# A change to a kernel

A Trainium2 kernel in Tile for eight cores. Each change is traced through the code before it is run; then its result is given, and at the end why.

## The inputs

From the reference program:

~~~python
D_MODEL = 2048
BATCH = 1
SEQ = 256
DEPTH = 1
CHUNK = 64
HEAD_DIM = 64
D_SSD = D_MODEL
D_RWKV = D_MODEL
D_MIX = D_SSD + D_RWKV
SSD_HEADS = D_SSD // HEAD_DIM
SSD_GROUPS = 4
SSD_HPG = SSD_HEADS // SSD_GROUPS
SSD_STATE = 128
CONV_WIDTH = 4
D_XBC = D_SSD + 2 * SSD_GROUPS * SSD_STATE
RWKV_HEADS = D_RWKV // HEAD_DIM
DECAY_LORA = 96
AAA_LORA = 96
GATE_LORA = 256
D_RWKV_IN = 3 * D_RWKV + DECAY_LORA + AAA_LORA + GATE_LORA
D_IN = D_SSD + D_XBC + SSD_HEADS + D_RWKV_IN
D_FF = -(-8 * D_MODEL // (3 * 256)) * 256
RMS_EPS = 1e-6
GATED_NORM_EPS = 1e-5
GN_EPS = 64e-5
kernel_name = "hymba_style_ssd_rwkv7_hybrid_block"
_first_inputs = setup_float32
_narrow_inputs = setup_float32
~~~

The reference program's inputs, by name, type and shape, before any split over the cores:

~~~text
x: bfloat16 [1, 256, 2048]
norm1_g: bfloat16 [1, 2048]
w_in: bfloat16 [1, 2048, 11744]
ssd_conv_w: bfloat16 [1, 4, 3072]
ssd_conv_b: bfloat16 [1, 3072]
ssd_dt_bias: bfloat16 [1, 32]
ssd_A_log: bfloat16 [1, 32]
ssd_D: bfloat16 [1, 32]
ssd_norm_g: bfloat16 [1, 2048]
rwkv_mu: bfloat16 [1, 6592]
rwkv_w0: bfloat16 [1, 2048]
rwkv_w2: bfloat16 [1, 96, 2048]
rwkv_a0: bfloat16 [1, 2048]
rwkv_a2: bfloat16 [1, 96, 2048]
rwkv_g2: bfloat16 [1, 256, 2048]
rwkv_k_k: bfloat16 [1, 2048]
rwkv_k_a: bfloat16 [1, 2048]
rwkv_r_k: bfloat16 [1, 2048]
rwkv_gn_w: bfloat16 [1, 2048]
rwkv_gn_b: bfloat16 [1, 2048]
w_out: bfloat16 [1, 4096, 2048]
norm2_g: bfloat16 [1, 2048]
w_gate: bfloat16 [1, 2048, 5632]
w_up: bfloat16 [1, 2048, 5632]
w_down: bfloat16 [1, 5632, 2048]
norm_f_g: bfloat16 [2048]
~~~

## The kernel

This version passes the check below. Parts that the changes do not touch are left out, as marked.

~~~python
import numpy as np
import ml_dtypes
import concourse.bass as bass
import concourse.tile as tile
from concourse import mybir
F32 = mybir.dt.float32
BF = mybir.dt.bfloat16
AF = mybir.ActivationFunctionType
OP = mybir.AluOpType
AX = mybir.AxisListType
GROUPS = [list(range(8))]
ALL8 = ("core_a", "core_b", "hbm")
D = 2048
O_Z, O_XS, O_B, O_C, O_DT = 0, 2048, 4096, 4608, 5120
O_R = 5152
O_K, O_V, O_L = O_R + 2048, O_R + 4096, O_R + 6144
DC = 0.6065306597126334
PR_G1, PR_MU, PR_MUL = 0, 8, 11
PR_W0, PR_A0, PR_KK, PR_KA, PR_RK, PR_CBX, PR_CWX, PR_CBB, PR_CWB, PR_SNG = 0, 1, 2, 3, 4, 5, 6, 10, 11, 15
def input_shard_spec():
    s8 = (None, ALL8)
    return {
        "ssd_dt_bias": s8, "ssd_A_log": s8, "ssd_D": s8, "ssd_norm_g": s8,
        "rwkv_w0": s8, "rwkv_a0": s8, "rwkv_k_k": s8, "rwkv_k_a": s8, "rwkv_r_k": s8,
        "rwkv_gn_w": s8, "rwkv_gn_b": s8,
        "rwkv_w2": (None, None, ALL8), "rwkv_a2": (None, None, ALL8), "rwkv_g2": (None, None, ALL8),
        "w_gate": (None, None, ALL8), "w_up": (None, None, ALL8), "w_down": (None, ALL8, None),
    }
# ... lines 29 to 31 left out
    def add(name, a):
        off[name] = (sum(c.shape[1] for c in cols), a.shape[1])
        cols.append(a.astype(np.float32))
# ... lines 35 to 45 left out
    for cg in range(8):
# ... lines 47 to 51 left out
def kernel(tc, ins, outs):
    nc = tc.nc
    out = outs[0]
    V, S, G, T, SP = nc.vector, nc.scalar, nc.gpsimd, nc.tensor, nc.sync
# ... lines 56 to 65 left out
    with ExitStack() as es:
# ... lines 67 to 74 left out
        def psA(name, shape=(128, 512), dt=F32):
            return pA.tile(list(shape), dt, name=name, tag="a")
        def psB(name, shape=(128, 512), dt=F32):
            return pB.tile(list(shape), dt, name=name, tag="b")
        def st(name, shape, dt=BF):
            return wp.tile(list(shape), dt, name=name)
        def st0(name, shape, dt=BF):
            return p0.tile(list(shape), dt, name=name)
        def stt(tag, name, shape, dt=BF, bufs=2):
            return wp.tile(list(shape), dt, name=name, tag=tag, bufs=bufs)
        def wtile(name, shape, off, dt=BF):
            return wt.tile(list(shape), dt, name=name, offset=off)
        O_WL, O_X, O_XT = 49152, 49152 + 2304, 49152 + 2304 + 8192
        O_LOR, O_CS = O_XT + 8192, O_XT + 12288
        def after(a, b):
            tc.add_manual_dep(a.ins, b.ins.name, mybir.DependencyInfo(mybir.DependencyClass.Sync, mybir.DependencyReason.DATA), reason="pace")
# ... lines 91 to 104 left out
        S.dma_start(out=cst[:, 0:130], in_=c_dram[:, 0:130])
        S.dma_start(out=prow[PR_G1:PR_G1 + 8, :], in_=ins["norm1_g"][0, :].rearrange("(r c) -> r c", c=256))
        def C(name):
            o, n = coff[name]
            return cst[:, o:o + n]
        ident = C("ident")
# ... lines 111 to 120 left out
        def wload(name, base):
            t = wtile(name, [128, 16, 256], len(wreg) * 8192)
            wreg[name] = t
            ds = []
            for q in range(2):
                ds.append(SP.dma_start(out=t[:, q * 8:(q + 1) * 8, :], in_=w_in[:, q * 8:(q + 1) * 8, bass.ds(pid * 256 + base, 256)]))
            return t, ds
        wK, _ = wload("wK", O_K)
        wR, _ = wload("wR", O_R)
        G.dma_start(out=small[64:68, 0:1], in_=ins["ssd_dt_bias"][0, :].unsqueeze(1))
        G.dma_start(out=small[64:68, 1:2], in_=ins["ssd_A_log"][0, :].unsqueeze(1))
# ... lines 132 to 150 left out
        V.memset(nh[:], -0.5)
        def rsqrt(dst, src, scale, eps, n):
            V.tensor_scalar(dst, src, scale, eps, op0=OP.mult, op1=OP.add)
            return G.tensor_tensor(dst, dst, nh[:, 0:n], op=OP.pow)
        junk = st0("junk", [128, 256])
# ... lines 156 to 160 left out
        HD = D // 2
        S.activation(xj[:, 0:HD], x_sb[:, 0, 0:HD], AF.Square, accum_out=ss[:, 0, 0:1])
        V.tensor_tensor_reduce(out=xj[:, HD:D], in0=x_sb[:, 0, HD:], in1=x_sb[:, 0, HD:], scale=1.0, scalar=0.0,
                               op0=OP.mult, op1=OP.add, accum_out=ss[:, 0, 1:2])
# ... lines 165 to 167 left out
        def gset(dst, val):
            after(G.memset(dst, val), pow0)
# ... lines 170 to 176 left out
        for tt in range(2):
# ... lines 178 to 198 left out
        def proj(ps, w, c0, m=128, ks=range(16)):
            for k in ks:
                T.matmul(ps[0:m, :], w[:, k, c0:c0 + m], xT[:, k, :], start=(k == 0), stop=(k == 15))
        def shift_gen(name, w, row, r, pss=None):
            a = stt("sha", name + "_a", [128, 2, 256])
            b = stt("shb", name + "_b", [128, 2, 257])
# ... lines 205 to 220 left out
        for tt, b in ((0, 0), (0, 1), (1, 0), (0, 2), (1, 1), (1, 2)):
# ... lines 222 to 231 left out
        with tc.collective(replica_groups=GROUPS, shared_outs=[lor[:]], sems=1, stream="lora") as cc:
            (sem,) = cc.sems
            inc = cc.remote_dma_broadcast_einops(lor[:], lo[:], remote_sem=sem, repeat="R p f -> S p R f")
            cc.wait_inc(sem, inc, acquire=[lor[:]])
        dtt = st("dtt", [128, 256], F32)
        gset(dtt[:], 0.0)
        V.tensor_copy(dtt[64:68, :], psL[64:68, :])
        kk0 = st("k0", [128, 2, 256])
        for _ in shift_gen("k0", wK, 1, kk0, psK):
# ... lines 241 to 248 left out
        def P(i, r):
            return pc[:, i, r:r + 1]
# ... lines 251 to 264 left out
        for tt in range(2):
# ... lines 266 to 275 left out
        late = []
        def ld(dst, src, paced=None):
            d = SP.dma_start(out=dst, in_=src)
            late.append(d)
            after(d, lo_done)
            return d
# ... lines 282 to 286 left out
        wX, _ = wload("wX", O_XS)
        c32 = st0("c32", [128, 384], F32)
        ld(c32[:], f_dram[:, :])
        def rowb(name, src):
            t = st(name, [128, 256])
            ld(t[:], src.partition_broadcast(128))
            return t
# ... lines 294 to 304 left out
        xo = st0("xo", [128, 2, 256])
        ld(xo[:], x[0].rearrange("(a t) c -> a t c", a=2)[:, bass.ds(pid * 16, 16), :].rearrange("a i (cg c) -> (i cg) a c", cg=8))
        nrow = st0("nrow", [128, 512])
# ... lines 308 to 310 left out
        n2f = st0("n2f", [128, 512])
        n2, nf = n2f[:, 0:256], n2f[:, 256:512]
        big = list(zd)
        def ldb(dst, src):
            d = SP.dma_start(out=dst, in_=src)
            after(d, big[-2])
            big.append(d)
        wO = st0("wO", [128, 4, D])
# ... lines 319 to 324 left out
        wGU = []
        def load_ffn():
            for q in range(2):
                for j, w in enumerate((wg, wu)):
                    t = wtile("wF%d%d" % (q, j), [128, 8, 704], (q * 2 + j) * 11264)
                    wGU.append(t)
                    for s in range(2):
                        ldb(t[:, s * 4:s * 4 + 4, :], w[:, q * 8 + s * 4:q * 8 + s * 4 + 4, :])
            wD.extend(wtile("wD%d" % j, [128, D], O_XT + (j - 4) * 4096) for j in (4, 5))
            G.memset(wD[5][64:128, :], 0.0)
            for j in range(6):
                n = 128 if j < 5 else 64
                ldb(wD[j][0:n, :], ins["w_down"][0][j * 128:j * 128 + n, :])
# ... lines 338 to 363 left out
        def halves(t, i):
            return t[:, i, :].rearrange("p (b c) -> p b c", b=2)
# ... lines 366 to 387 left out
        def c4(t):
            return t[:].rearrange("p a (b c) -> p a b c", b=2)
        rk = st("rk", [128, 2, 256])
        def prep():
            for i in range(2):
                S.activation(kp[:, i, :], tha[:, i, :], AF.Identity, scale=pd[:, i, 6:7], bias=pd[:, i, 7:8])
            V.tensor_tensor(kp[:], kp[:], kk0[:], op=OP.mult)
            V.tensor_tensor(c4(kh), c4(kp), Wi[:], op=OP.mult)
            for e in range(2):
                sl = slice(e * 64, e * 64 + 64)
                V.tensor_tensor(arz[sl, e::2, :, 1, :], c4(rr)[sl], Wc[sl, :, :, 2:130], op=OP.mult)
            G.tensor_tensor(ar[:, :, 1, 0, :], c4(kkr)[:, :, 1], Wc[:, :, 1, 1:129], op=OP.mult)
            G.tensor_tensor(ar[:, :, 1, 1, :], c4(rr)[:, :, 1], Wc[:, :, 1, 2:130], op=OP.mult)
            after(S.activation(sg[0:64], lor[:, 0:4, :], AF.Tanh, scale=0.5), dcol_i)
        def bc4(name):
            return C(name).unsqueeze(1).to_broadcast([128, 4, 128])
        def ev(eng, dst, src):
            if eng is S:
                S.activation(dst, src, AF.Copy)
            else:
                V.tensor_copy(dst, src)
        Ak, Rk, Rb, P2, P2T, Mo2 = {}, {}, {}, {}, {}, {}
        def score(name, c, src, ar_):
            ps = psB(name, [128, 4, 128])
            for h in range(4):
                T.matmul(ps[:, h, :], src[:, h // 2, c * 128:c * 128 + 128], arz[:, h, c, ar_, :], start=True, stop=True)
            return ps
        def mm4(name, l, r):
            ps = psB(name, [128, 4, 128])
            for h in range(4):
                T.matmul(ps[:, h, :], l[:, h, :], r[:, h, :], start=True, stop=True)
            return ps
        def sb4(name):
            return stt("ch", name, [128, 4, 128], bufs=15)
        def chain(c):
            slow = c == 1
            def copy(eng, dst, src):
                if slow or eng is S:
                    S.activation(dst, src, AF.Copy)
                else:
                    V.tensor_copy(dst, src)
            def masked(dst, ps, mask, scaled=False):
                if slow:
                    for h in range(4):
# ... lines 432 to 441 left out
            def mm4add(name, l, r, q, dst):
                ps = psB(name, [128, 4, 128])
                for h in range(4):
                    T.matmul(ps[:, h, :], l[:, h, :], r[:, h, :], start=True, stop=not slow)
                    if slow:
                        T.matmul(ps[:, h, :], ident, q[:, h, :], start=False, stop=True)
                if slow:
                    S.activation(dst[:], ps[:], AF.Copy)
                else:
                    V.tensor_tensor(dst[:], ps[:], q[:], op=OP.add)
# ... lines 452 to 469 left out
            (G if slow else V).tensor_tensor(Q1[:], M1[:], bc4("ident"), op=OP.add)
# ... lines 471 to 497 left out
            V.tensor_tensor(N8[:], b[:], bc4("ident"), op=OP.add)
            mm4add("q7", N4, Q2, Q2, Q3)
            yield
            PT = sb4("PT0_%d" % c)
# ... lines 502 to 507 left out
            for lv in range(2):
                z = mm4("z1", Mo[lv], PT)
                ZT = sb4("ZT%d_%d" % (lv, c))
                copy(S, ZT[:], z[:])
                yield
                if lv == 0:
                    PTn = sb4("PT%d_%d" % (lv + 1, c))
                    mm4add("z3", Pc, ZT, PT, PTn)
                    PT = PTn
# ... lines 517 to 526 left out
            P2[c] = Pc
        def tokmajor(name, src, tt, scale=None):
            tp = psA(name + "p", [128, 4, 64], BF)
            for i in range(2):
                T.transpose(tp[:, 2 * i:2 * i + 2, :], src[:, i, tt * 128:(tt + 1) * 128], ident)
            d = st(name, [128, 4, 64])
            if scale is None:
                S.activation(d[:], tp[:], AF.Copy)
            else:
                V.tensor_tensor(d[:], tp[:], scale.unsqueeze(2).to_broadcast([128, 4, 64]), op=OP.mult)
            return d
        vt, kt, bt, A1, A2 = {}, {}, {}, {}, {}
        bon = st("bon", [128, 2, 4], F32)
        def rwkv_side():
# ... lines 541 to 547 left out
            for tt in range(2):
                for i in range(2):
                    T.matmul(pbn[:, tt, 2 * i:2 * i + 2], rk[:, i, tt * 128:(tt + 1) * 128], C("hsel"), start=True, stop=True)
            V.tensor_copy(bon[:], pbn[:])
            vt[1] = tokmajor("vt1", vv, 1)
            V.tensor_scalar(sg[0:64], sg[0:64], 0.5, 0.5, op0=OP.mult, op1=OP.add)
            yield
            for tt in range(2):
                pg = psA("pg", [128, 256])
                for j in range(4):
                    T.matmul(pg[:], sg[:, 3 - j, tt * 128:(tt + 1) * 128], g2p[:, j, :], start=(j == 0), stop=(j == 3))
                g_sb = st("g_sb%d" % tt, [128, 256])
                S.activation(g_sb[:], pg[:], AF.Copy)
                a1, a2 = st("a1_%d" % tt, [128, 256]), st("a2_%d" % tt, [128, 4, 64])
                G.tensor_tensor(a1[:], g_sb[:], gnw[:], op=OP.mult)
                G.tensor_tensor(a2[:], vt[tt][:], bon[:, tt, :].unsqueeze(2).to_broadcast([128, 4, 64]), op=OP.mult)
                a2f = a2[:].rearrange("p a b -> p (a b)")
                G.tensor_tensor(a2f, a2f, gnb[:], op=OP.add)
                G.tensor_tensor(a2f, a2f, g_sb[:], op=OP.mult)
                A1[tt], A2[tt] = a1, a2
                yield
        dsm = st("dsm", [128, 2], F32)
        yT = st0("yT", [128, 4, 256])
        yz = st("yz", [128, 2, 256])
        srs = st0("srs", [128, 2], F32)
        def conv_proj(name, w, i, cwr, box):
            ps = psA(name + "ps", [128, 256])
            proj(ps, w, i * 128, ks=range(8))
            yield
            proj(ps, w, i * 128, ks=range(8, 16))
            e = stt("cve", name + "_e", [128, 260])
            V.memset(e[:, 0:4], 0.0)
            S.activation(e[:, 4:260], ps[:], AF.Copy)
            box.append((name, i, e, cwr))
            yield
        def conv_silu(box, hc):
            name, i, e, cwr = box.pop(0)
            pcv = stt("cvd", name + "cv", [128, 256], F32)
            E = V
# ... lines 587 to 589 left out
            th, hx = stt("cvt", name + "_t", [128, 256]), stt("cvh", name + "_h", [128, 256])
            S.activation(th[:], pcv[:], AF.Tanh, scale=0.5, bias=hcb[:, i, hc:hc + 1])
            S.activation(hx[:], pcv[:], AF.Identity, scale=0.5, bias=hcb[:, i, hc:hc + 1])
            o = st(name, [128, 256])
            V.scalar_tensor_tensor(o[:], th[:], 1.0, hx[:], op0=OP.add, op1=OP.mult)
            return o
        def softplus():
            V.tensor_copy(dsm[64:68, :], small[64:68, 0:2])
            S.activation(dsm[64:68, 1:2], dsm[64:68, 1:2], AF.Exp)
            S.activation(dtt[64:68, :], dtt[64:68, :], AF.Softplus, bias=dsm[64:68, 0:1])
            S.activation(warm[64:68], dtt[64:68, 0:1], AF.Exp)
        def ssd():
# ... lines 602 to 613 left out
            gset(dta[:], 0.0)
            G.tensor_copy(dta[64:68, :], adt[64:68, :])
            G.tensor_tensor(adt[64:68, :], adt[64:68, :], dta[64:68, :], op=OP.subtract)
            G.tensor_copy(dta[96:100, :], dta[64:68, :])
            G.tensor_copy(dta[64:68, :], adt[64:68, :])
            G.tensor_tensor(dta[32:36, :], adt[64:68, :], dta[64:68, :], op=OP.subtract)
            yield from conv_proj("xs1", wX, 1, PR_CWX, box)
            xs = [conv_silu(box, 0), conv_silu(box, 0)]
            CB = []
            for tt in range(2):
                n = 256 - tt * 128
                ps = psA("cbp", [128, n])
                T.matmul(ps[:], Bc[:, tt * 128:(tt + 1) * 128], Cc[:, tt * 128:256], start=True, stop=True)
                cbt = st("cb%d" % tt, [128, n])
                S.activation(cbt[:], ps[:], AF.Copy)
                CB.append(cbt)
            dcl = st("dcl", [128, 2, 2, 4], F32)
            for tt in range(2):
                tp = psA("dtp", [128, 128])
                T.transpose(tp[:], dtt[:, tt * 128:(tt + 1) * 128], c32[:, 0:128])
                V.tensor_copy(dcl[:, tt, 0, :], tp[:, 64:68])
                V.tensor_scalar(dcl[:, tt, 1, :], tp[:, 96:100], -1.0, None, op0=OP.mult)
            yield
            zz = st("zz", [128, 2, 256])
            Ms, Xd = [], []
            for tt in range(2):
                ps = psA("zps", [128, 256])
                for k in range(8):
                    T.matmul(ps[:], xT[:, k, tt * 128:(tt + 1) * 128], wZ[:, k, :], start=(k == 0), stop=False)
                yield
                for k in range(8, 16):
                    T.matmul(ps[:], xT[:, k, tt * 128:(tt + 1) * 128], wZ[:, k, :], start=False, stop=(k == 15))
                th, hz = stt("cvt", "zt%d" % tt, [128, 256]), stt("cvh", "zh%d" % tt, [128, 256])
                S.activation(th[:], ps[:], AF.Tanh, scale=0.5)
                S.activation(hz[:], ps[:], AF.Copy, scale=0.5)
                V.scalar_tensor_tensor(zz[:, tt, :], th[:], 1.0, hz[:], op0=OP.add, op1=OP.mult)
                tp = psA("xtp", [128, 4, 64], BF)
                for i in range(2):
                    T.transpose(tp[:, 2 * i:2 * i + 2, :], xs[i][:, tt * 128:(tt + 1) * 128], ident)
                xd = st("xd%d" % tt, [128, 4, 64])
                V.tensor_tensor(xd[:], tp[:], dcl[:, tt, 0, :].unsqueeze(2).to_broadcast([128, 4, 64]), op=OP.mult)
                Xd.append(xd)
                yield
            load_ffn()
            for tt in range(2):
                n = 256 - tt * 128
                m = st("ssm%d" % tt, [128, 4, n])
                for h in range(4):
                    ps = psA("lps", [128, n])
                    T.matmul(ps[:], C("sel%d" % h), dta[:, tt * 128:256], start=True, stop=False)
                    T.matmul(ps[:, 0:128], ident, C("neg"), start=False, stop=True)
                    S.activation(m[:, h, :], ps[:], AF.Exp, bias=dcl[:, tt, 1, h:h + 1])
                    if h == 1:
                        yield
                V.tensor_tensor(m[:], m[:], CB[tt][:].unsqueeze(1).to_broadcast([128, 4, n]), op=OP.mult)
                Ms.append(m)
                yield
            sq = st("sq", [128, 2], F32)
            for lt in range(2):
                ps = psA("yps", [128, 4, 64])
                for i in range(2):
                    T.matmul(ps[:, 2 * i:2 * i + 2, :], xs[i][:, lt * 128:(lt + 1) * 128], Dd[i][:], start=True, stop=False)
                    for h in (2 * i, 2 * i + 1):
                        for tt in range(lt + 1):
                            o = (lt - tt) * 128
                            T.matmul(ps[:, h, :], Ms[tt][:, h, o:o + 128], Xd[tt][:, h, :], start=False, stop=(tt == lt and h == 2 * i + 1))
                V.tensor_tensor(yz[:, lt, :], ps[:].rearrange("p a b -> p (a b)"), zz[:, lt, :], op=OP.mult)
                S.activation(junk[:, 0:256], yz[:, lt, :], AF.Square, accum_out=sq[:, lt:lt + 1])
            sqr = st("sqr", [128, 8, 2], F32)
            with tc.collective(replica_groups=GROUPS, shared_outs=[sqr[:]], sems=1, stream="sq") as cc:
                (sem,) = cc.sems
                inc = cc.remote_dma_broadcast_einops(sqr[:], sq[:], remote_sem=sem, repeat="R p f -> S p R f")
                cc.wait_inc(sem, inc, acquire=[sqr[:]])
            yield
            ssd_out(0)
            ssd_out(1)
            yield
            sqm = st("sqm", [128, 2, 8], F32)
            V.tensor_tensor(sqm[:], sqr[:].rearrange("p r t -> p t r"), pmask[:].unsqueeze(1).to_broadcast([128, 2, 8]), op=OP.mult)
            V.tensor_reduce(srs[:], sqm[:], axis=AX.X, op=OP.add)
            rsqrt(srs[:], srs[:], 1.0, 1e-5, 2)
        def to_yT(k0, src, tt):
            tp = psB("ytp", [128, 2, 128], BF)
            for i in range(2):
                T.transpose(tp[:, i, :], src[:, i * 128:(i + 1) * 128], ident)
            S.activation(yT[:, k0:k0 + 2, tt * 128:(tt + 1) * 128], tp[:], AF.Copy)
        def ssd_out(tt):
            tp = psB("ytp", [128, 2, 128], BF)
            for i in range(2):
                T.transpose(tp[:, i, :], yz[:, tt, i * 128:(i + 1) * 128], ident)
            for i in range(2):
                S.activation(yT[:, i, tt * 128:(tt + 1) * 128], tp[:, i, :], AF.Copy, scale=P(i, PR_SNG))
        Sb = st("Sb", [128, 2, 128])
        def mm4n(ps, l, r, start=True, stop=True):
            for h in range(4):
                T.matmul(ps[:, h, :], l[:, h, :], r[:, h, :], start=start, stop=stop)
        def chunk_out(c):
            ps = psB("rhs", [128, 4, 64])
            for i in range(2):
                if c:
                    T.matmul(ps[:, 2 * i:2 * i + 2, :], ar[:, i, c, 0, :], Sb[:, i, :], start=True, stop=False)
                for h in (2 * i, 2 * i + 1):
                    T.matmul(ps[:, h, :], Ak[c][:, h, :], vt[c][:, h, :], start=(c == 0), stop=(c == 0 or h == 2 * i + 1))
            rh = st("rh%d" % c, [128, 4, 64])
            S.activation(rh[:], ps[:], AF.Copy)
            yield
            w = st("w%d" % c, [128, 4, 64])
            ps = psB("wps", [128, 4, 64])
            mm4n(ps, P2[c], rh)
            V.tensor_copy(w[:], ps[:])
            yield
            x_ = st("x%d" % c, [128, 4, 64])
            ps = psB("xps", [128, 4, 64])
            mm4n(ps, Mo2[c], w)
            V.tensor_copy(x_[:], ps[:])
            yield
            ps = psB("ups", [128, 4, 64])
            mm4n(ps, P2[c], x_)
            us = st("us%d" % c, [128, 4, 64])
            V.tensor_tensor(us[:], ps[:], w[:], op=OP.add)
            yield
            py = psB("py", [128, 4, 64])
            for i in range(2):
                if c:
                    T.matmul(py[:, 2 * i:2 * i + 2, :], ar[:, i, c, 1, :], Sb[:, i, :], start=True, stop=False)
                for h in (2 * i, 2 * i + 1):
                    T.matmul(py[:, h, :], Rk[c][:, h, :], vt[c][:, h, :], start=(c == 0), stop=False)
                    T.matmul(py[:, h, :], Rb[c][:, h, :], us[:, h, :], start=False, stop=(c == 0 or h == 2 * i + 1))
            mean = st("mean%d" % c, [128, 4], F32)
            var = st("var%d" % c, [128, 4], F32)
            yc = st("yc%d" % c, [128, 4, 64])
            y2 = rh
            V.tensor_reduce(mean[:], py[:], axis=AX.X, op=OP.add)
            V.scalar_tensor_tensor(yc[:], mean[:].unsqueeze(2).to_broadcast([128, 4, 64]), -1.0 / 64, py[:], op0=OP.mult, op1=OP.add)
            yield
            V.tensor_tensor(y2[:], yc[:], yc[:], op=OP.mult)
            V.tensor_reduce(var[:], y2[:], axis=AX.X, op=OP.add)
            yield
            rsqrt(var[:], var[:], 1.0 / 64, 64e-5, 4)
            V.tensor_tensor(yc[:], yc[:], A1[c][:].rearrange("p (a b) -> p a b", a=4), op=OP.mult)
            yield
            if c == 0:
                pS = psB("pS", [128, 2, 128])
                for i in range(2):
                    hs = slice(2 * i, 2 * i + 2)
                    T.matmul(pS[:, i, :], kt[0][:, hs, :], vt[0][:, hs, :], start=True, stop=False)
                    T.matmul(pS[:, i, :], bt[0][:, hs, :], us[:, hs, :], start=False, stop=True)
                for i in range(2):
                    V.scalar_tensor_tensor(Sb[:, i, :], pS[:, i, :], dcol[:, i:i + 1], C("bd64"), op0=OP.mult, op1=OP.mult)
            yo = w[:].rearrange("p a b -> p (a b)")
            for h in range(4):
                V.scalar_tensor_tensor(w[:, h, :], yc[:, h, :], var[:, h:h + 1], A2[c][:, h, :], op0=OP.mult, op1=OP.add)
            yield
            to_yT(2, yo, c)
        def run(*gens):
            for _ in gens[0]:
                for g in gens[1:]:
                    next(g, None)
        def drain(*gens):
            gens = list(gens)
            while gens:
                for g in list(gens):
                    if next(g, gens) is gens:
                        gens.remove(g)
        hres = st0("hres", [128, 2, 256], F32)
        def evac(dst, src, j):
            if j % 2:
                S.activation(dst, src, AF.Copy)
            else:
                V.tensor_copy(dst, src)
        def scatter_sum(tag, piece, part, rec, res):
            for q in range(2):
                for j in (2 * q, 2 * q + 1):
                    piece(j, part[:, j * 512:(j + 1) * 512])
                    yield
                cols = slice(q * 1024, q * 1024 + 1024)
                with tc.collective(replica_groups=GROUPS, shared_outs=[rec[q][:]], sems=1, stream="rs%s%d" % (tag, q)) as cc:
                    (sem,) = cc.sems
                    inc = cc.remote_dma_broadcast_einops(rec[q][:], part[:, cols], remote_sem=sem, rearrange="R (S a) f -> S (R a) f")
                    cc.wait_inc(sem, inc, acquire=[rec[q][:]])
            yield
            ps = psB("rps", [128, 256])
            for cg in range(8):
                if cg == 4:
                    yield
                T.matmul(ps[:], C("E%d" % cg), rec[cg // 4][:, (cg % 4) * 256:(cg % 4 + 1) * 256], start=(cg == 0), stop=(cg == 7))
            res.append(ps)
        def norm(tag, h, gain, v):
            q = st0("q" + tag, [128, 1], F32)
            S.activation(junk[:, 0:256], h, AF.Square, accum_out=q[:])
            yield
            ps = psB("nps", [128, 1])
            T.matmul(ps[:], c32[:, 128:256], q[:], start=True, stop=True)
            r = st0("r" + tag, [128, 1], F32)
            rsqrt(r[:], ps[:], 1.0, 1e-6, 1)
            V.scalar_tensor_tensor(v[:], h, r[:], gain, op0=OP.mult, op1=OP.mult)
            yield
        def outproj(a):
            def piece(j, dst):
                pss = []
                for k0 in (0, 2):
                    ps = (psB if k0 else psA)("ops", [128, 512])
                    for k in (k0, k0 + 1):
                        T.matmul(ps[:], yT[:, k, a * 128:(a + 1) * 128], wO[:, k, j * 512:(j + 1) * 512], start=(k == k0), stop=(k == k0 + 1))
                    pss.append(ps)
                S.activation(dst, pss[1][:], AF.Copy)
                V.scalar_tensor_tensor(dst, pss[0][:], srs[:, a:a + 1], dst, op0=OP.mult, op1=OP.add)
            return piece
        vT, rBs = {}, {}
        def ex(a, part, rec, ev_):
            res = []
            yield from scatter_sum("o%d" % a, outproj(a), part, rec, res)
            V.tensor_tensor(hres[:, a, :], res[0][:], xo[:, a, :], op=OP.add)
            v = st("v%d" % a, [128, 256])
            V.tensor_tensor(v[:], hres[:, a, :], n2, op=OP.mult)
            q, r = st0("qn%d" % a, [128, 1], F32), st0("rn%d" % a, [128, 1], F32)
            S.activation(junk[:, 0:256], hres[:, a, :], AF.Square, accum_out=q[:])
            yield
            tp = psB("vtp", [128, 2, 128], BF)
            for j in range(2):
                T.transpose(tp[:, j, :], v[:, j * 128:(j + 1) * 128], ident)
            mine = st("vm%d" % a, [128, 8, 2, 16])
            V.tensor_copy(mine[:], tp[:].rearrange("p j (i c) -> p c j i", c=8))
            with tc.collective(replica_groups=GROUPS, shared_outs=[ev_[:]], sems=1, stream="ag%d" % a) as cc:
                (sem,) = cc.sems
                inc = cc.remote_dma_broadcast_einops(ev_[:], mine[:].rearrange("p c j i -> p (c j i)"), remote_sem=sem, repeat="R p f -> S p R f")
                ps = psB("nps", [128, 1])
                T.matmul(ps[:], c32[:, 128:256], q[:], start=True, stop=True)
                rsqrt(r[:], ps[:], 1.0, 1e-6, 1)
                rd, rrow = st0("rd%d" % a, [128, 16], F32), st0("rrow%d" % a, [128, 16], F32)
                V.tensor_scalar(rd[:], C("mask16"), r[:], None, op0=OP.mult)
                ps = psB("rbp", [128, 16])
                T.matmul(ps[:], c32[:, 256:384], rd[:], start=True, stop=True)
                V.tensor_copy(rrow[:], ps[:])
                cc.wait_inc(sem, inc, acquire=[ev_[:]])
            yield
            rB = st0("rB%d" % a, [128, 8, 16], F32)
            with tc.collective(replica_groups=GROUPS, shared_outs=[rB[:]], sems=1, stream="rb%d" % a) as cc:
                (sem,) = cc.sems
                inc = cc.remote_dma_broadcast_einops(rB[:], rrow[:], remote_sem=sem, repeat="R p f -> S p R f")
                cc.wait_inc(sem, inc, acquire=[rB[:]])
            rBs[a] = rB[:].rearrange("p r i -> p (r i)")
            vT[a] = ev_
            yield
        def ffn(a, act):
            e = vT[a][:].rearrange("p r (k i) -> p r k i", i=16)
            V.memset(act[64:128, 5, :], 0.0)
            def gu(ps, which, j):
                for k in range(16):
                    T.matmul(ps[:], wGU[(k // 8) * 2 + which][:, k % 8, j * 128:(j + 1) * 128], e[:, :, k, :], start=(k == 0), stop=(k == 15))
            rB = rBs[a]
            for j in range(5):
                pg = psA("fg", [128, 128])
                gu(pg, 0, j)
                yield
                pu = psA("fu", [128, 128])
                gu(pu, 1, j)
                gr, gs = (p0.tile([128, 128], dt, name="%s%d_%d" % (t, a, j), tag=t, bufs=2) for t, dt in (("gr", F32), ("gs", BF)))
                V.tensor_tensor(gr[:], pg[:], rB, op=OP.mult)
                S.activation(gs[:], gr[:], AF.Silu)
                ur = p0.tile([128, 128], F32, name="ur%d_%d" % (a, j), tag="ur", bufs=2)
                V.tensor_tensor(ur[:], pu[:], rB, op=OP.mult)
                V.tensor_tensor(act[:, j, :], gs[:], ur[:], op=OP.mult)
                yield
            pg = psA("fg", [128, 128])
            for k in range(16):
                T.matmul(pg[:], wE[:, k, :], e[:, :, k, :], start=(k == 0), stop=(k == 15))
            gr, gs, us_ = (p0.tile([n, 128], dt, name="%s%d_5" % (t, a), tag=t, bufs=2) for t, dt, n in (("gr", F32, 128), ("gs", BF, 64), ("ur", F32, 64)))
            V.tensor_tensor(gr[:], pg[:], rB, op=OP.mult)
            S.activation(gs[:], gr[0:64, :], AF.Silu)
            V.tensor_copy(us_[:], gr[64:128, :])
            V.tensor_tensor(act[0:64, 5, :], gs[:], us_[:], op=OP.mult)
            yield
        def down(a, act, part, rec):
            def piece(j, dst):
                ps = psA("dps", [128, 512])
                for k in range(6):
                    T.matmul(ps[:], act[:, k, :], wD[k][:, j * 512:(j + 1) * 512], start=(k == 0), stop=(k == 5))
                if j == 3:
                    V.tensor_copy(dst[:, 0:256], ps[:, 0:256])
                    S.activation(dst[:, 256:512], ps[:, 256:512], AF.Copy)
                else:
                    evac(dst, ps[:], j)
            res = []
            yield from scatter_sum("d%d" % a, piece, part, rec, res)
            hf = st("hf%d" % a, [128, 256], F32)
            V.tensor_tensor(hf[:], res[0][:], hres[:, a, :], op=OP.add)
            y = st("y%d" % a, [128, 256])
            yield from norm("f%d" % a, hf[:], nf, y)
            fin = st("fin%d" % a, [128, 8, 256])
            o = out[0, a * 128:(a + 1) * 128, :].rearrange("(r i) (cg c) -> (i cg) r c", i=16, cg=8)
            for q in range(2):
                rows = slice(q * 64, q * 64 + 64)
                with tc.collective(replica_groups=GROUPS, shared_outs=[fin[rows]], sems=1, stream="fin%d%d" % (a, q)) as cc:
                    (sem,) = cc.sems
                    inc = cc.remote_dma_broadcast_einops(fin[rows], y[rows], remote_sem=sem, repeat="R p f -> S p R f")
                    cc.wait_inc(sem, inc, acquire=[fin[rows]])
            yield
            SP.dma_start(out=o[0:64], in_=fin[0:64])
            S.dma_start(out=o[64:128], in_=fin[64:128])
        f, side, c0, c1 = ssd(), rwkv_side(), chain(0), chain(1)
        next(gV)
        next(gV)
        next(c0)
        prep()
        softplus()
        next(gV)
        next(gV, None)
        next(f)
        next(c1)
        next(f)
        next(c0)
        next(side)
        next(f)
        for n, _ in enumerate(c0):
            next(f, None)
            next(side, None)
            if n % 2:
                next(c1)
        drain(side)
        es.enter_context(tc.manual_schedule(engines={mybir.EngineType.PE, mybir.EngineType.DVE, mybir.EngineType.Activation}))
        def second():
            yield from c1
            yield from chunk_out(1)
        def step(g, n=1):
            for _ in range(n):
                next(g, None)
        o0, sec = chunk_out(0), second()
        step(o0)
        step(f)
        step(o0)
        step(f)
        step(o0)
        step(f)
        step(o0)
        step(f)
        step(o0)
        step(f)
        step(sec)
        step(o0)
        step(f)
        step(sec)
        step(o0)
        step(f)
        step(sec)
        step(o0, 3)
        step(f, 9)
        pn2 = psA("pn2", [128, 512])
        T.matmul(pn2[:], C("cgsel"), nrow[:], start=True, stop=True)
        S.activation(n2f[:], pn2[:], AF.Copy)
        part0 = wtile("part0", [128, D], 45056)
        rec0 = [wtile("rec0_%d" % q, [128, 1024], O_LOR + q * 2048) for q in range(2)]
        ev0 = wtile("ev0", [128, 8, 256], O_CS)
        e0 = ex(0, part0, rec0, ev0)
        step(e0, 4)
        step(sec, 2)
        step(e0)
        step(sec)
        step(e0)
        step(e0)
        step(sec, 3)
        step(e0)
        step(sec)
        step(e0, 3)
        act0 = wtile("act0", [128, 6, 128], O_X + 4096)
        wE = wtile("wE", [128, 16, 128], O_X)
        f0 = ffn(0, act0)
        step(f0, 2)
        for _ in sec:
            step(f0)
        mix_pool.__exit__(None, None, None)
        wp = es.enter_context(tc.sbuf_pool(name="late", bufs=1, reuse_waits="tile"))
        def bufs(tag):
            return st("part" + tag, [128, D]), [st("rec%s_%d" % (tag, q), [128, 1024]) for q in range(2)]
        ev1 = st("ev1", [128, 8, 256])
        e1 = ex(1, *bufs("o1"), ev1)
        for q in range(2):
            for j in range(2):
                G.tensor_copy(wE[:, q * 8:q * 8 + 8, j * 64:j * 64 + 64], wGU[q * 2 + j][:, :, 640:704])
        act1 = st("act1", [128, 6, 128])
        step(e1, 4)
        for _ in f0:
            step(e1)
        d0 = down(0, act0, *bufs("d0"))
        step(e1)
        for _ in range(4):
# ... lines 1000 to 1003 left out
        for _ in f1:
# ... lines 1005 to 1008 left out
~~~

## The check

Each version is built for the chip and then run in the instruction-level simulator with its race detector on. The run must end, and the outputs must be finite and agree with the reference within bounds. A version can fail by a data race, a semaphore race, a deadlock, NaN or inf, wrong values, a read of memory that it has not written, or a refusal by the build. The simulator fills memory that was never written with NaN and refuses most reads of bytes that still belong to an earlier tile. Tile gives a tile its slot at its first write; tiles of one tag take their slots in the order in which the code first writes them, while other ready work may be reordered; a deadlock over slots is found when the kernel is built.

## Change 1, to the kernel above

~~~diff
--- before.py
+++ after.py
@@ -569,7 +569,7 @@
         dsm = st("dsm", [128, 2], F32)
         yT = st0("yT", [128, 4, 256])
         yz = st("yz", [128, 2, 256])
-        srs = st0("srs", [128, 2], F32)
+        srs = st("srs", [128, 2], F32)
         def conv_proj(name, w, i, cwr, box):
             ps = psA(name + "ps", [128, 256])
             proj(ps, w, i * 128, ks=range(8))
@@ -634,8 +634,22 @@
                 V.tensor_copy(dcl[:, tt, 0, :], tp[:, 64:68])
                 V.tensor_scalar(dcl[:, tt, 1, :], tp[:, 96:100], -1.0, None, op0=OP.mult)
             yield
+            Ms = []
+            for tt in range(2):
+                n = 256 - tt * 128
+                m = st("ssm%d" % tt, [128, 4, n])
+                for h in range(4):
+                    ps = psA("lps", [128, n])
+                    T.matmul(ps[:], C("sel%d" % h), dta[:, tt * 128:256], start=True, stop=False)
+                    T.matmul(ps[:, 0:128], ident, C("neg"), start=False, stop=True)
+                    S.activation(m[:, h, :], ps[:], AF.Exp, bias=dcl[:, tt, 1, h:h + 1])
+                    if h == 1:
+                        yield
+                V.tensor_tensor(m[:], m[:], CB[tt][:].unsqueeze(1).to_broadcast([128, 4, n]), op=OP.mult)
+                Ms.append(m)
+                yield
             zz = st("zz", [128, 2, 256])
-            Ms, Xd = [], []
+            Xd = []
             for tt in range(2):
                 ps = psA("zps", [128, 256])
                 for k in range(8):
@@ -655,19 +669,6 @@
                 Xd.append(xd)
                 yield
             load_ffn()
-            for tt in range(2):
-                n = 256 - tt * 128
-                m = st("ssm%d" % tt, [128, 4, n])
-                for h in range(4):
-                    ps = psA("lps", [128, n])
-                    T.matmul(ps[:], C("sel%d" % h), dta[:, tt * 128:256], start=True, stop=False)
-                    T.matmul(ps[:, 0:128], ident, C("neg"), start=False, stop=True)
-                    S.activation(m[:, h, :], ps[:], AF.Exp, bias=dcl[:, tt, 1, h:h + 1])
-                    if h == 1:
-                        yield
-                V.tensor_tensor(m[:], m[:], CB[tt][:].unsqueeze(1).to_broadcast([128, 4, n]), op=OP.mult)
-                Ms.append(m)
-                yield
             sq = st("sq", [128, 2], F32)
             for lt in range(2):
                 ps = psA("yps", [128, 4, 64])
@@ -679,19 +680,22 @@
                             T.matmul(ps[:, h, :], Ms[tt][:, h, o:o + 128], Xd[tt][:, h, :], start=False, stop=(tt == lt and h == 2 * i + 1))
                 V.tensor_tensor(yz[:, lt, :], ps[:].rearrange("p a b -> p (a b)"), zz[:, lt, :], op=OP.mult)
                 S.activation(junk[:, 0:256], yz[:, lt, :], AF.Square, accum_out=sq[:, lt:lt + 1])
+                yield
             sqr = st("sqr", [128, 8, 2], F32)
             with tc.collective(replica_groups=GROUPS, shared_outs=[sqr[:]], sems=1, stream="sq") as cc:
                 (sem,) = cc.sems
                 inc = cc.remote_dma_broadcast_einops(sqr[:], sq[:], remote_sem=sem, repeat="R p f -> S p R f")
                 cc.wait_inc(sem, inc, acquire=[sqr[:]])
             yield
-            ssd_out(0)
-            ssd_out(1)
-            yield
             sqm = st("sqm", [128, 2, 8], F32)
             V.tensor_tensor(sqm[:], sqr[:].rearrange("p r t -> p t r"), pmask[:].unsqueeze(1).to_broadcast([128, 2, 8]), op=OP.mult)
             V.tensor_reduce(srs[:], sqm[:], axis=AX.X, op=OP.add)
             rsqrt(srs[:], srs[:], 1.0, 1e-5, 2)
+            yield
+            for tt in range(2):
+                V.tensor_scalar(yz[:, tt, :], yz[:, tt, :], srs[:, tt:tt + 1], None, op0=OP.mult)
+                ssd_out(tt)
+                yield
         def to_yT(k0, src, tt):
             tp = psB("ytp", [128, 2, 128], BF)
             for i in range(2):
@@ -745,10 +749,8 @@
             y2 = rh
             V.tensor_reduce(mean[:], py[:], axis=AX.X, op=OP.add)
             V.scalar_tensor_tensor(yc[:], mean[:].unsqueeze(2).to_broadcast([128, 4, 64]), -1.0 / 64, py[:], op0=OP.mult, op1=OP.add)
-            yield
             V.tensor_tensor(y2[:], yc[:], yc[:], op=OP.mult)
             V.tensor_reduce(var[:], y2[:], axis=AX.X, op=OP.add)
-            yield
             rsqrt(var[:], var[:], 1.0 / 64, 64e-5, 4)
             V.tensor_tensor(yc[:], yc[:], A1[c][:].rearrange("p (a b) -> p a b", a=4), op=OP.mult)
             yield
@@ -758,13 +760,16 @@
                     hs = slice(2 * i, 2 * i + 2)
                     T.matmul(pS[:, i, :], kt[0][:, hs, :], vt[0][:, hs, :], start=True, stop=False)
                     T.matmul(pS[:, i, :], bt[0][:, hs, :], us[:, hs, :], start=False, stop=True)
+            yield
+            yo = w[:].rearrange("p a b -> p (a b)")
+            V.tensor_tensor(yc[:], yc[:], var[:].unsqueeze(2).to_broadcast([128, 4, 64]), op=OP.mult)
+            V.tensor_tensor(w[:], yc[:], A2[c][:], op=OP.add)
+            to_yT(2, yo, c)
+            yield
+            if c == 0:
                 for i in range(2):
                     V.scalar_tensor_tensor(Sb[:, i, :], pS[:, i, :], dcol[:, i:i + 1], C("bd64"), op0=OP.mult, op1=OP.mult)
-            yo = w[:].rearrange("p a b -> p (a b)")
-            for h in range(4):
-                V.scalar_tensor_tensor(w[:, h, :], yc[:, h, :], var[:, h:h + 1], A2[c][:, h, :], op0=OP.mult, op1=OP.add)
-            yield
-            to_yT(2, yo, c)
+            yield
         def run(*gens):
             for _ in gens[0]:
                 for g in gens[1:]:
@@ -781,7 +786,7 @@
                 S.activation(dst, src, AF.Copy)
             else:
                 V.tensor_copy(dst, src)
-        def scatter_sum(tag, piece, part, rec, res):
+        def scatter(tag, piece, part, rec):
             for q in range(2):
                 for j in (2 * q, 2 * q + 1):
                     piece(j, part[:, j * 512:(j + 1) * 512])
@@ -792,12 +797,13 @@
                     inc = cc.remote_dma_broadcast_einops(rec[q][:], part[:, cols], remote_sem=sem, rearrange="R (S a) f -> S (R a) f")
                     cc.wait_inc(sem, inc, acquire=[rec[q][:]])
             yield
+        def row_sum(rec, res):
             ps = psB("rps", [128, 256])
+            res.append(ps)
             for cg in range(8):
                 if cg == 4:
                     yield
                 T.matmul(ps[:], C("E%d" % cg), rec[cg // 4][:, (cg % 4) * 256:(cg % 4 + 1) * 256], start=(cg == 0), stop=(cg == 7))
-            res.append(ps)
         def norm(tag, h, gain, v):
             q = st0("q" + tag, [128, 1], F32)
             S.activation(junk[:, 0:256], h, AF.Square, accum_out=q[:])
@@ -808,52 +814,81 @@
             rsqrt(r[:], ps[:], 1.0, 1e-6, 1)
             V.scalar_tensor_tensor(v[:], h, r[:], gain, op0=OP.mult, op1=OP.mult)
             yield
-        def outproj(a):
+        def outproj(a, pss=None):
             def piece(j, dst):
-                pss = []
-                for k0 in (0, 2):
-                    ps = (psB if k0 else psA)("ops", [128, 512])
-                    for k in (k0, k0 + 1):
-                        T.matmul(ps[:], yT[:, k, a * 128:(a + 1) * 128], wO[:, k, j * 512:(j + 1) * 512], start=(k == k0), stop=(k == k0 + 1))
-                    pss.append(ps)
-                S.activation(dst, pss[1][:], AF.Copy)
-                V.scalar_tensor_tensor(dst, pss[0][:], srs[:, a:a + 1], dst, op0=OP.mult, op1=OP.add)
+                ps = pss[j] if pss else psB("ops", [128, 512])
+                if not pss:
+                    for k in range(4):
+                        outmm(a, ps, j, k)
+                evac(dst, ps[:], j)
             return piece
+        def outmm(a, ps, j, k):
+            T.matmul(ps[:], yT[:, k, a * 128:(a + 1) * 128], wO[:, k, j * 512:(j + 1) * 512], start=(k == 0), stop=(k == 3))
         vT, rBs = {}, {}
-        def ex(a, part, rec, ev_):
-            res = []
-            yield from scatter_sum("o%d" % a, outproj(a), part, rec, res)
-            V.tensor_tensor(hres[:, a, :], res[0][:], xo[:, a, :], op=OP.add)
-            v = st("v%d" % a, [128, 256])
-            V.tensor_tensor(v[:], hres[:, a, :], n2, op=OP.mult)
-            q, r = st0("qn%d" % a, [128, 1], F32), st0("rn%d" % a, [128, 1], F32)
-            S.activation(junk[:, 0:256], hres[:, a, :], AF.Square, accum_out=q[:])
-            yield
-            tp = psB("vtp", [128, 2, 128], BF)
+        gT = st0("gT", [128, 2, 8])
+        def gains():
+            pn2 = psB("pn2", [128, 512])
+            T.matmul(pn2[:], C("cgsel"), nrow[:], start=True, stop=True)
+            S.activation(n2f[:], pn2[:], AF.Copy)
+            tp = psB("gtp", [128, 2, 8], BF)
             for j in range(2):
-                T.transpose(tp[:, j, :], v[:, j * 128:(j + 1) * 128], ident)
+                T.transpose(tp[:, j, :], nrow[0:8, j * 128:(j + 1) * 128], ident[0:8, 0:8])
+            V.tensor_copy(gT[:], tp[:])
+        def ex(a, part, rec, ev_, pss=None):
+            if a == 0:
+                pT = psB("pT", [128, 2, 8, 16])
+                for j in range(2):
+                    T.matmul(pT[:, j].rearrange("p c i -> p i c"), xo[:, a, j * 128:(j + 1) * 128], ident, start=(j == 0), stop=False)
+            yield from scatter("o%d" % a, outproj(a, pss), part, rec)
+            if a == 0:
+                for cg in range(8):
+                    for j in range(2):
+                        o = (cg % 4) * 256 + j * 128
+                        T.matmul(pT[:, j, cg, :], rec[cg // 4][:, o:o + 128], C("E0")[:, 0::8], start=False, stop=(cg == 7 and j == 1))
+                    if cg == 3:
+                        yield
+                src = pT[:]
+            else:
+                res = []
+                yield from row_sum(rec, res)
+                hb = st("hb%d" % a, [128, 256])
+                V.tensor_tensor(hb[:], res[0][:], xo[:, a, :], op=OP.add)
+                yield
+                tp = psB("vtp", [128, 2, 128], BF)
+                for j in range(2):
+                    T.transpose(tp[:, j, :], hb[:, j * 128:(j + 1) * 128], ident)
+                src = tp[:].rearrange("p j (i c) -> p j c i", c=8)
             mine = st("vm%d" % a, [128, 8, 2, 16])
-            V.tensor_copy(mine[:], tp[:].rearrange("p j (i c) -> p c j i", c=8))
+            V.tensor_tensor(mine[:].rearrange("p c j i -> p j c i"), src, gT[:].unsqueeze(3).to_broadcast([128, 2, 8, 16]), op=OP.mult)
             with tc.collective(replica_groups=GROUPS, shared_outs=[ev_[:]], sems=1, stream="ag%d" % a) as cc:
                 (sem,) = cc.sems
                 inc = cc.remote_dma_broadcast_einops(ev_[:], mine[:].rearrange("p c j i -> p (c j i)"), remote_sem=sem, repeat="R p f -> S p R f")
-                ps = psB("nps", [128, 1])
-                T.matmul(ps[:], c32[:, 128:256], q[:], start=True, stop=True)
-                rsqrt(r[:], ps[:], 1.0, 1e-6, 1)
-                rd, rrow = st0("rd%d" % a, [128, 16], F32), st0("rrow%d" % a, [128, 16], F32)
-                V.tensor_scalar(rd[:], C("mask16"), r[:], None, op0=OP.mult)
-                ps = psB("rbp", [128, 16])
-                T.matmul(ps[:], c32[:, 256:384], rd[:], start=True, stop=True)
-                V.tensor_copy(rrow[:], ps[:])
                 cc.wait_inc(sem, inc, acquire=[ev_[:]])
-            yield
+            vT[a] = ev_
+            yield
+            if a == 0:
+                res = []
+                for _ in row_sum(rec, res):
+                    pass
+            V.tensor_tensor(hres[:, a, :], res[0][:], xo[:, a, :], op=OP.add)
+            q, r = st0("qn%d" % a, [128, 1], F32), st0("rn%d" % a, [128, 1], F32)
+            S.activation(junk[:, 0:256], hres[:, a, :], AF.Square, accum_out=q[:])
+            yield
+            ps = psB("nps", [128, 1])
+            T.matmul(ps[:], c32[:, 128:256], q[:], start=True, stop=True)
+            rsqrt(r[:], ps[:], 1.0, 1e-6, 1)
+            yield
+            rd, rrow = st0("rd%d" % a, [128, 16], F32), st0("rrow%d" % a, [128, 16], F32)
+            V.tensor_scalar(rd[:], C("mask16"), r[:], None, op0=OP.mult)
+            ps = psB("rbp", [128, 16])
+            T.matmul(ps[:], c32[:, 256:384], rd[:], start=True, stop=True)
+            V.tensor_copy(rrow[:], ps[:])
             rB = st0("rB%d" % a, [128, 8, 16], F32)
             with tc.collective(replica_groups=GROUPS, shared_outs=[rB[:]], sems=1, stream="rb%d" % a) as cc:
                 (sem,) = cc.sems
                 inc = cc.remote_dma_broadcast_einops(rB[:], rrow[:], remote_sem=sem, repeat="R p f -> S p R f")
                 cc.wait_inc(sem, inc, acquire=[rB[:]])
             rBs[a] = rB[:].rearrange("p r i -> p (r i)")
-            vT[a] = ev_
             yield
         def ffn(a, act):
             e = vT[a][:].rearrange("p r (k i) -> p r k i", i=16)
@@ -861,11 +896,11 @@
             def gu(ps, which, j):
                 for k in range(16):
                     T.matmul(ps[:], wGU[(k // 8) * 2 + which][:, k % 8, j * 128:(j + 1) * 128], e[:, :, k, :], start=(k == 0), stop=(k == 15))
-            rB = rBs[a]
             for j in range(5):
                 pg = psA("fg", [128, 128])
                 gu(pg, 0, j)
                 yield
+                rB = rBs[a]
                 pu = psA("fu", [128, 128])
                 gu(pu, 1, j)
                 gr, gs = (p0.tile([128, 128], dt, name="%s%d_%d" % (t, a, j), tag=t, bufs=2) for t, dt in (("gr", F32), ("gs", BF)))
@@ -895,7 +930,8 @@
                 else:
                     evac(dst, ps[:], j)
             res = []
-            yield from scatter_sum("d%d" % a, piece, part, rec, res)
+            yield from scatter("d%d" % a, piece, part, rec)
+            yield from row_sum(rec, res)
             hf = st("hf%d" % a, [128, 256], F32)
             V.tensor_tensor(hf[:], res[0][:], hres[:, a, :], op=OP.add)
             y = st("y%d" % a, [128, 256])
@@ -926,9 +962,11 @@
         next(side)
         next(f)
         for n, _ in enumerate(c0):
-            next(f, None)
+            next(f)
             next(side, None)
-            if n % 2:
+            if n >= 5:
+                next(f, None)
+            if n == 1:
                 next(c1)
         drain(side)
         es.enter_context(tc.manual_schedule(engines={mybir.EngineType.PE, mybir.EngineType.DVE, mybir.EngineType.Activation}))
@@ -943,44 +981,45 @@
         step(f)
         step(o0)
         step(f)
-        step(o0)
-        step(f)
-        step(o0)
-        step(f)
-        step(o0)
-        step(f)
         step(sec)
         step(o0)
         step(f)
         step(sec)
         step(o0)
+        step(sec)
+        step(o0)
         step(f)
+        step(o0)
         step(sec)
-        step(o0, 3)
-        step(f, 9)
-        pn2 = psA("pn2", [128, 512])
-        T.matmul(pn2[:], C("cgsel"), nrow[:], start=True, stop=True)
-        S.activation(n2f[:], pn2[:], AF.Copy)
+        step(o0)
+        step(f)
+        pss = [psA("ops", [128, 512]) for _ in range(4)]
+        for k in (0, 1, 2, 3):
+            for j in range(4):
+                outmm(0, pss[j], j, k)
         part0 = wtile("part0", [128, D], 45056)
         rec0 = [wtile("rec0_%d" % q, [128, 1024], O_LOR + q * 2048) for q in range(2)]
         ev0 = wtile("ev0", [128, 8, 256], O_CS)
-        e0 = ex(0, part0, rec0, ev0)
-        step(e0, 4)
+        e0 = ex(0, part0, rec0, ev0, pss)
+        step(e0, 5)
+        step(o0, 2)
+        step(f, 3)
+        gains()
         step(sec, 2)
         step(e0)
-        step(sec)
-        step(e0)
-        step(e0)
-        step(sec, 3)
         step(e0)
         step(sec)
-        step(e0, 3)
+        step(e0, 2)
+        step(sec)
         act0 = wtile("act0", [128, 6, 128], O_X + 4096)
         wE = wtile("wE", [128, 16, 128], O_X)
         f0 = ffn(0, act0)
-        step(f0, 2)
-        for _ in sec:
-            step(f0)
+        step(f0)
+        step(e0)
+        for _ in f0:
+            if next(sec, 1) == 1:
+                break
+        step(sec)
         mix_pool.__exit__(None, None, None)
         wp = es.enter_context(tc.sbuf_pool(name="late", bufs=1, reuse_waits="tile"))
         def bufs(tag):
~~~

### Trace

1. The diff, hunk by hunk.
- `srs` moves from `p0` to `wp`, [128,2] F32.
- `ssd`: the `Ms` block (tag-a `lps`) moves ahead of the `zps` block, and `load_ffn()` now follows both. A yield is added per `lt`. `ssd_out` moves after `rsqrt(srs...)`, with `yz` scaled in place.
- `chunk_out`: two yields go, `pS` stays open across yields, `w` is formed by two wide operations, and `Sb` is written after `to_yT`.
- `scatter_sum` splits into `scatter` and `row_sum`. `outproj` drops `srs`; `outmm` fills four tag-a banks `pss`.
- New `gT` and `gains`. `ex` uses `pT` (tag b) for a = 0, and `rB` is exchanged later.
- `ffn`: `rB = rBs[a]` moves after the first yield of each trip. `down` calls both halves.
- Driver: fewer early `next(c1)`, other step counts, and a new loop over `f0` that steps `sec`.

2. `yz` and `srs`. `V.tensor_scalar(yz..., srs[:, tt:tt + 1]...)` follows `rsqrt(srs[:]...)`, which ends in a GpSimd pow. Tile orders GpSimd against VectorE on that tile. The square sum reads `yz` before the scaling. `outproj` no longer multiplies by `srs`, so the factor is applied once. `srs` has no reader after `mix_pool.__exit__`. This closes.

3. `pT` arithmetic. It is 2·8·16 F32 = 1 KiB, one bank. The j = 0 matmul has `start=True`, clearing the whole bank's bits. The j = 1 matmul has `start=False` and meets clear bits in its own columns, so it overwrites; the Trainium skill's PSUM page gives that rule. The `rec` matmuls then add. Does `C("E0")[:, 0::8]` select the right rows? `row_sum` places token i of column group cg at row i·8+cg, so E0's columns 0, 8, …, 120 are the 16 token selectors, provided the left-out constants follow that use. Output [128,16] fits `pT[:, j, cg, :]`. Shapes agree.

4. `gT`: written by `V.tensor_copy(gT[:], tp[:])` in `gains()`, called before the `e0` step that forms `mine`. The multiply has one PSUM input and one SBUF input for a = 0, and likewise for a = 1. Legal on VectorE.

5. `chunk_out(0)`. Yields: rh 1, w 2, x 3, us 4, yc 5, pS 6, `to_yT` 7, Sb 8. The driver gives `o0` seven steps before the `outmm` loop (2+1+1+1+1+1), so `yT[:, 2:4, 0:128]` is written by then. `step(o0, 2)` writes `Sb` and releases `pS`, ahead of `step(sec, 2)`. The slot counts of tags a and b are in left-out lines; `pss` needs four tag-a slots at once, and that cannot be checked here.

6. Does `ssd_out(0)` precede `outmm`? Let a be the yields in the left-out part of `ssd`. After it: xs1 2, dcl 1, `Ms` 4, `zps` 4, `yps` 2, sqr 1, sqm 1. So `ssd_out(0)` runs in call a+16. Let Y be the yields of `chain`; two are consumed before the enumeration, so N = Y−2 trips. Calls of `f` before `outmm`: 3 + N + (N−5) + 5 = 2N+3 when N is at least 5. The condition is 2Y−1 ≥ a+16.

7. What does that demand? `Bc`, `Cc` and the first xs tile are used in printed lines, but their projections are in the left-out part; `conv_proj` yields twice each. If these are driven in the same way as xs1, a is at least 6 and Y at least 12. With a = 7 and Y = 12 the count is exactly 23 = 23. The left-out lines stop this from being a proof.

8. The new loop `for _ in f0: if next(sec, 1) == 1: break`. In `ffn(0)`, five j trips give 10 yields, and call 11 runs the last block, `T.matmul(pg[:], wE[:, k, :], ...)`. Who writes `wE`? Only `G.tensor_copy(wE[:, q * 8:q * 8 + 8, ...], wGU...)`, which the code reaches after `mix_pool.__exit__` and after `e1` is created, hence after this loop. So the loop must stop `f0` at call 10 or before.

9. Calls of chain 1 and `sec` before the loop: `next(c1)` 1, the `n == 1` trip 1, then `step(sec)` 4, then 2, 1, 1, in total 10. `sec` has Y + 8 yields and is exhausted on call Y+9. Loop trip k makes `f0` call 1+k and then `sec` call 10+k, so the break falls in trip k = Y−1, where `f0` call is Y, unless `f0` ends first. The condition is Y ≤ 10.
- First trip: `f0` call 2, `sec` call 11.
- Middle trip 5: `f0` call 6, `sec` call 15.
- Trip 10, if Y is 11 or more: `f0` call 11 reads `wE`, with its copies not yet issued.

10. The two conditions together. Step 9 needs Y ≤ 10; step 6 then allows a ≤ 3. Three projections with two yields each make 6. With Y = 12, trip 10 reads `wE`, trip 11 ends `f0`, and the trailing `step(sec)` makes call 21 and finishes `sec`, which is what that extra line fits. With a smaller Y and a of at least 4, `outmm(0, ...)` instead reads `yT[:, 0:2, 0:128]` before `ssd_out(0)`. Could Tile repair either order? Its dependencies come from accesses in code order, and PE is under `manual_schedule`; a read issued ahead of its writer is not made to wait for it.

11. In the code before the change the `f0` loop was paced by `for _ in sec`, with more `c1` calls made beforehand. With Y = 12 the sum is 1+5 early calls and 10 steps, leaving 4 yields, and `f0` had 2+4 = 6 calls. The `wE` copies then came first. The change removes four early `c1` calls and two driver `sec` steps, and this margin goes.

12. Remaining: with `f0` consumed, `for _ in f0: step(e1)` gives `e1` no steps. `e1` now needs 11 calls for `rBs[1]`; the later calls are partly left out. `rB = rBs[a]` for a = 0 is reached only after `step(e0)`, its tenth call, has set `rBs[0]`, so that one closes.

13. Forecast: the likeliest first failure is the tail matmul of `ffn(0)` reading `wE`, at bytes `O_X` onward, before the copies that fill it; the alternative order failure on `yT` is of the same kind. The residue of doubt is the unseen yield counts: only a ≤ 3 with Y ≤ 10 would let both reads be satisfied.

Verdict before the run: it reads memory that it has not written, or goes out of bounds (chance of passing: 23 in 100).

### Result

The version read memory that it had not written, or went out of bounds.

~~~text
concourse.bass_interp.WorkerFailure: Worker process crashed during simulation: 1 (exit code 1), 2 (exit code 1), 3 (exit code 1), 4 (exit code 1), 5 (exit code 1), 6 (exit code 1), 7 (exit code 1), 8 (exit code 1)
Worker 1 raised RuntimeError: Attempt to read data for sbuf tensor wE_1439 (id: 204) accessed memory that's potentially conflicting with
- arz_490 (line 86, id: 76)
(The other workers' errors are in this exception's `raised`, and on stderr.)
~~~

## Trying a fix

Steps 8 to 10 found it: `wE_1439` is read by the tail of `ffn(0)` before its copies, while its bytes at `O_X` still belong to `arz_490`. The new `for _ in f0` loop sets it off. Its `f0` calls must end at the tenth, whatever `sec` has left.

~~~diff
--- before.py
+++ after.py
@@ -1017,8 +1017,9 @@
         step(f0)
         step(e0)
-        for _ in f0:
-            if next(sec, 1) == 1:
-                break
-        step(sec)
+        for _ in range(9):
+            step(f0)
+            step(sec)
+        for _ in sec:
+            pass
         mix_pool.__exit__(None, None, None)
         wp = es.enter_context(tc.sbuf_pool(name="late", bufs=1, reuse_waits="tile"))
~~~

The loop now makes `f0` calls 2 to 10, then `sec` is drained before `mix_pool.__exit__`. Call 11, the tail with `wE`, falls after the four `G.tensor_copy` lines, so its matmuls wait for them. `e1` gains one step, which can only bring `rBs[1]` sooner. What is left is slot order with that extra step, and wrong values or a race that the crash hid, since the reordered `yT` products were never compared. Chance of passing: 77 in 100.

The patched version passed the check.

The pass confirms the order fault on `wE` and shows no second fault; the patched version was not run on a chip. The patch cures the fault and gives up the break on `sec`: what `sec` has left runs without `f0` between. "the four `G.tensor_copy` lines" is one line, run four times. "must end at the tenth" holds only while the copies stay there; issuing them before `f0`'s tail is another place to mend.

## Why change 1 failed

The deciding rule, that the simulator refuses most reads of bytes that still belong to an earlier tile, comes from the statement of the check. `wE` is placed by offset, and its bytes become its own only at its first write. The kernel before the change was protected by pacing: `for _ in sec: step(f0)` on a `sec` already further on. A chip, not run, would multiply by stale `arz` bytes and give wrong outputs.

The trace in hindsight. The forecast was right, and by the real cause. Step 9 decided it: 10 earlier calls of `sec`, the end on call Y+9 and `f0` call 11 on trip 10 all recount correctly.

Steps 6, 7, 9 and 10 rested on the left-out yields of `chain` and `ssd`; step 7 guessed a and Y. The result settles Y of at least 11. The alternative fault on `yT` was not what the message reports. The patched version keeps the same `f` and `o0` steps before `outmm`, and its pass shows that `ssd_out(0)` came first in the simulator. It also closes the doubt of step 12 about too few `e1` calls, for a version in which `for _ in f0: step(e1)` gives `e1` one step.

To carry over. When generators interleaved by hand are re-paced, count the call on which each one first reads a tile, and check that its writer stands earlier in code order, above all where a loop ends on another generator's exhaustion.
